# A change to a kernel

A Trainium2 kernel in raw Bass. Each change is traced through the code before it is run; then its result is given, and at the end why.

## The inputs

From the reference program:

~~~python
D_MODEL = 1024
BATCH = 1
SEQ = 256
DEPTH = 2
HEAD_DIM = 64
A_Q_HEADS = 8
A_KV_HEADS = 2
A_GROUP = A_Q_HEADS // A_KV_HEADS
WINDOW = 128
BLOCK = 128
ROPE_THETA = 500000.0
ROPE_DIM = HEAD_DIM // 4
A_WIDTH = A_Q_HEADS * HEAD_DIM
KV_WIDTH = A_KV_HEADS * HEAD_DIM
B_GROUPS = 8
B_GROUP_DIM = 64
B_WIDTH = B_GROUPS * B_GROUP_DIM
CHUNK = 128
EVEN_IN_WIDTH = A_WIDTH + 2 * KV_WIDTH + 2 * B_WIDTH
EVEN_MIX_WIDTH = A_WIDTH + B_WIDTH
POOL_WINDOWS = (2, 4, 8, 16)
POOL_GROUPS = len(POOL_WINDOWS)
POOL_WIDTH = D_MODEL
POOL_GROUP_DIM = POOL_WIDTH // POOL_GROUPS
MEM_LEN = 256
X_HEADS = 4
X_HEAD_DIM = D_MODEL // X_HEADS
N_EXPERTS = 16
N_EXPERT_GROUPS = 4
EXPERTS_PER_GROUP = N_EXPERTS // N_EXPERT_GROUPS
TOP_K = 2
D_EXPERT = D_MODEL // 2
ALPHA = (2.0 * DEPTH) ** 0.25
BETA = (8.0 * DEPTH) ** -0.25
LN_EPS = 1e-5
GRID_W = 64
CTX_LEN = 256
N_MIXERS = 3
Q_BLOCK = 128
ROPE_BASE = 10000.0
NORM_EPS = 1e-6
DIFF_DH = 64
DIFF_HEADS = D_MODEL // (2 * DIFF_DH)
def setup_inputs(seed=0):
    out = dict(first_inputs(seed))
    for name, value in second_inputs(seed + 1).items():
        if name != "x":
            out[name + "_2"] = value
    return out
def setup_inputs(seed=0):
    import zlib
    import numpy as np
    out = dict(_drawn_inputs(seed))
    spreads = {}
    factors = {'l0_sinks': 8.0,
     'l0_sgu_ln_b': 5.392,
     'ada_b_2': 3.25,
     'norm1_g_2': 8.0,
     'norm2_g_2': 6.848,
     'diff_q_norm_2': 8.0,
     'diff_k_norm_2': 8.0,
     'diff_lambda_q1_2': 64.0,
     'diff_lambda_k1_2': 64.0,
     'diff_lambda_q2_2': 8.0,
     'diff_lambda_k2_2': 8.0,
     'diff_subln_2': 8.0,
     'gqa_q_norm_2': 8.0,
     'gqa_k_norm_2': 8.0}
    for name, (base, spread) in spreads.items():
        noise = np.random.default_rng([zlib.crc32(name.encode()), seed]).standard_normal(out[name].shape)
        drawn = base * np.exp(spread * noise) if base else spread * noise
        out[name] = jnp.asarray(drawn.astype(out[name].dtype))
    for name, factor in factors.items():
        out[name] = (out[name] * factor).astype(out[name].dtype)
    return out
~~~

## The kernel

This version passes the check below. Parts that the changes do not touch are left out, as marked.

~~~python
from contextlib import ExitStack
import math
import numpy as np
import concourse.bass as bass
from concourse import mybir
F32 = mybir.dt.float32
F32R = mybir.dt.float32r
I32 = mybir.dt.int32
ACT = mybir.ActivationFunctionType
ALU = mybir.AluOpType
AXX = mybir.AxisListType.X
P = 128
TOK = 256
NT = TOK // P
D = 1024
KC = D // P
TILE = 2048
RAW, RING = 4, 4
# ... lines 19 to 35 left out
T_IOTA, T_FOLD = 384, 448
PAIR = dict(made=2, slots=2, gu=8, hidden=8, down=4, spread=2)
def gated_tiles(n_f):
    return n_f + n_f // 2
TOTAL = (2 * 24
         + 12 + 4 + gated_tiles(F_FFN // P) + 2
# ... lines 42 to 48 stand in the diff
MOE_AT = [N_MOD + 16 + gated_tiles(F_FFN // P) + 2 + 7 + 20]
MOE_AT.append(MOE_AT[0] + MOE_TILES + 5 + 20)
def by_vector(n):
    return n < N_MOD and n % 2 == 1 or any(0 <= n - at - 2 < MOE_TILES - 3 and n % 2 == at % 2 for at in MOE_AT)
def lo_count(n):
    mine = sum(by_vector(j) for j in range(n + 1))
    return (True, mine) if by_vector(n) else (False, n + 1 - mine)
class Count:
    STRIDE = dict(tile=LOOP_TILES, wb=8, gu=8)
# ... lines 58 to 61 left out
    def get(self, name):
        return self.n.get(name, 0)
    def add(self, name, k=1):
        self.n[name] = self.get(name) + k
    def at(self, name, offset=0):
# ... lines 67 to 70 left out
    def lo(self, n, moe):
# ... lines 72 to 76 left out
    def leave(self, iterations):
        self.i = None
        for name, stride in self.stride.items():
            gone = self.get(name) - self.entered.get(name, 0)
            assert gone in (0, stride), (name, gone)
# ... lines 82 to 85 left out
def build(nc, A, out):
    ctx = ExitStack()
    with ctx:
        def sb(name, shape, dt=F32):
            return ctx.enter_context(nc.sbuf_tensor(name, shape, dt))
        def sem(name):
            return ctx.enter_context(nc.semaphore(name))
        def dram(name, shape):
            return nc.dram_tensor(name, shape, F32, kind="Internal").ap()
        raw = sb("raw", [P, RAW, TILE])
        w_hi = sb("w_hi", [P, RING, TILE], F32R)
        w_lo = sb("w_lo", [P, RING, TILE], F32R)
        X = sb("X", [P, NT, D])
        at_hi = sb("at_hi", [P, KC, TOK], F32R)
        at_lo = sb("at_lo", [P, KC, TOK], F32R)
# ... lines 101 to 103 left out
        KT = sb("KT", [P, KC, 512])
        V = sb("V", [P, 4, D])
        QT = sb("QT", [P, KC, TOK])
        PB = sb("PB", [P, 4, 512])
        PT = sb("PT", [P, 2, 4, TOK])
        PRM = sb("PRM", [P, 2, D])
# ... lines 110 to 114 left out
        affA = sb("affA", [P, KC])
        bc = sb("bc", [P, B_COLS])
        rw = sb("rw", [P, KC, N_EXP])
        rw_hi = sb("rw_hi", [P, KC, N_EXP], F32R)
        rw_lo = sb("rw_lo", [P, KC, N_EXP], F32R)
        cond = sb("cond", [P, 2, KC])
        cond_hi = sb("cond_hi", [P, KC, 2], F32R)
        cond_lo = sb("cond_lo", [P, KC, 2], F32R)
# ... lines 123 to 133 left out
        PS = ctx.enter_context(nc.psum_tensor("PS", [P, 8, 512], F32))
        mods_d = dram("mods_d", (2, 12 * D))
        kd_d, vd_d = dram("kd_d", (P, KC, TOK)), dram("vd_d", (P, NT, D))
        kg_d, vg_d = dram("kg_d", (P, 2, TOK)), dram("vg_d", (P, NT, TOK))
        raw_landed = [sem(f"raw_landed{i}") for i in range(RAW)]
# ... lines 139 to 142 left out
        wb_full, wb_freed = sem("wb_full"), sem("wb_freed")
        y_freed = sem("y_freed")
# ... lines 145 to 171 left out
        out_done = sem("out_done")
        PBf = PB[:, :, :].rearrange("p a b -> p (a b)")
        KTf = KT[:, :, :].rearrange("p a b -> p (a b)")
        Vf = V[:, :, :].rearrange("p a b -> p (a b)")
        PTf = PT[:, :, :, :].rearrange("p a b c -> p (a b c)")
# ... lines 177 to 184 stand in the diff
        WT = QTf[:, 1024:2048].rearrange("p (g t) -> p g t", g=8)
        cbc = KTf.rearrange("p (e t) -> p e t", t=TOK)
        silu_buf = PBf[:, 0:512].rearrange("p (s t) -> p s t", s=2)
        he_buf = PBf[:, 512:1024].rearrange("p (s t) -> p s t", s=2)
        xe = [t[:, :, :].rearrange("p a (b s) -> p (a b) s", s=P) for t in (he_hi, he_lo)]
# ... lines 190 to 199 left out
        def gate_of(cnd, layer, part):
            lo = layer * 6 * D + part * D
            return mods_d[cnd:cnd + 1, lo:lo + D].rearrange("a d -> (a d)").partition_broadcast(P)
# ... lines 203 to 205 left out
        for part in (2, 5):
            prm_loads.append([(0, gate_of(1, 0, part))])
        prm_loads.append([(0, (A["l0_sgu_ln_g"], A["l0_sgu_ln_b"]))])
        for layer in (0, 1):
            for n in (1, 2, 3):
                prm_loads.append([(0, rowb(A[f"l{layer}_ln{n}_g"])), (1, rowb(A[f"l{layer}_ln{n}_b"]))])
        for layer in (0, 1):
            for part in (2, 5):
                prm_loads.append([(0, gate_of(0, layer, part))])
        ada = [A["ada_w_2"][i] for i in range(2)]
# ... lines 216 to 241 left out
        for layer, rows in enumerate(mod_rows):
            col0 = layer * 6 * D
            for buf, at, n in rows:
                loads.append((buf[0:2, at:at + n], bias[col0:col0 + n].partition_broadcast(2)))
                col0 += n
        assert len(loads) == N_COLIN + N_SETUP
        block = ctx.enter_context(nc.Block())
        @block.sync
        def _(sp):
            c = Count()
            def load(pieces, moe=False):
                n = c.get("tile")
                slot = n % RAW
                if n >= RAW:
                    vector, value = c.lo(n - RAW, moe)
                    sp.wait_ge(lo_done_v if vector else lo_done, value)
                for dst, src in pieces(raw[:, slot, :]):
                    sp.dma_start(dst, src).then_inc(raw_landed[slot], 16)
                c.add("tile")
            def cols512(w, n0):
                for h in range(2):
# ... lines 263 to 266 left out
                    load(pieces)
            def cols256(w, n0):
# ... lines 269 to 272 left out
                load(pieces)
            def gated(gate, up, down, n_f, moe=False):
                def gu(q, f):
                    def pieces(t):
                        v = t.rearrange("p (g k n) -> p g k n", g=2, n=P)
                        return [(v[:, g, :, :], w(q, f).rearrange("(k p) n -> p k n", p=P))
                                for g, w in enumerate((gate, up))]
                    load(pieces, moe)
                def dn(q, f):
# ... lines 282 to 284 left out
                    load(pieces, moe)
# ... lines 286 to 306 left out
            def moe(layer):
                g, u, dw = (A[f"l{layer}_e_{s}"] for s in ("gate", "up", "down"))
                nf = F_EXPERT // P
                def part(w):
                    return lambda q, f: w[q * 2 + f // nf, :, (f % nf) * P:(f % nf + 1) * P]
                def down(q, f):
                    return dw[q * 2 + f // nf, (f % nf) * P:(f % nf + 1) * P, :]
                assert c.get("tile") == MOE_AT[layer]
                gated(part(g), part(u), down, N_EXP * nf, True)
            def gemm(w, n0, n1):
                for n in range(n0, n1, 512):
                    cols512(w, n)
# ... lines 319 to 330 stand in the diff
            gemm(gqa_in, D, D + 512)
            for layer in range(2):
                if layer == 0:
                    gemm(A["l0_w_in"], 0, 1536)
                    cols256(A["l0_w_in"], 1536)
                else:
                    gemm(A["l1_w_in"], 0, D)
                    pw = A["l1_pool_w"].rearrange("g (c p) d -> p g c d", p=P)
                    load(lambda t: [(t.rearrange("p (g c d) -> p g c d", g=4, c=2)[:, :, j, :], pw[:, :, j, :])
                                    for j in range(2)])
                gemm(A[f"l{layer}_w_out"], 0, D)
                by256(A[f"l{layer}_xkv"], 0, D)
                gemm(A[f"l{layer}_xkv"], D, 2 * D)
                by256(A[f"l{layer}_xq"], 0, D)
                gemm(A[f"l{layer}_xo"], 0, D)
                moe(layer)
            gemm(diff_in, 0, 3 * D)
            gemm(diff_out, 0, D)
            ffn(0)
            gemm(gqa_in, 0, D + 512)
            gemm(gqa_out, 0, D)
            ffn(1)
            assert c.get("tile") == TOTAL
# ... lines 354 to 359 left out
        def _(pool):
            c = Count()
            def lo():
                n = c.get("tile")
                if not by_vector(n):
                    pool.wait_ge(hi_done, c.at("tile", 1))
                    nc.gpsimd.tensor_tensor(w_lo[:, n % RING, :], raw[:, n % RAW, :],
                                            w_hi[:, n % RING, :].bitcast(F32), ALU.subtract).then_inc(lo_done, 1)
                c.add("tile")
            def lo_until(end, head=0):
                for _ in range(head):
                    lo()
                loops = (end - c.get("tile")) // LOOP_TILES
                with pool.Fori(0, loops) as i:
                    c.enter(i)
                    for _ in range(LOOP_TILES):
                        lo()
                    c.leave(loops)
                while c.get("tile") < end:
                    lo()
            lo_until(N_MOD)
# ... lines 381 to 385 left out
        def _(pe):
            c = Count()
            def tile_wait(moe=False):
                vector, value = c.lo(c.get("tile"), moe)
# ... lines 390 to 395 left out
            def wb_wait():
                if c.get("wb") >= 4:
                    pe.wait_ge(wb_freed, c.at("wb", -3))
                bank = PS[:, 4 + c.get("wb") % 4, :]
                c.add("wb")
                return bank
            def y_wait(pairs=1):
                if c.get("y") + pairs > 2:
                    pe.wait_ge(y_freed, c.get("y") + pairs - 2)
                at = c.get("y")
                c.add("y", pairs)
                return at % 2
            def parts(dst, s_hi, s_lo, m_hi, m_lo, first, last):
                pe.matmul(dst, s_hi, m_hi, start=first, stop=False)
                pe.matmul(dst, s_hi, m_lo, start=False, stop=False)
                return pe.matmul(dst, s_lo, m_hi, start=False, stop=last)
            def at_wait():
                pe.wait_ge(wb_freed, c.at("wb"))
# ... lines 414 to 416 left out
            def to_at(src):
                for t in range(NT):
                    transpose_src()
                    for h in range(2):
                        bank = wb_wait()
# ... lines 422 to 426 left out
            def gemm(groups, width=512):
                for _ in range(groups):
                    pair = y_wait()
                    tiles = width * KC // TILE
                    for h in range(tiles):
                        hi, lo = tile_wait()
                        nk = KC // tiles
                        for kk in range(nk):
                            k = h * nk + kk
                            for t in range(NT):
                                ins = parts(PS[:, 2 * pair + t, 0:width],
                                            at_hi[:, k, t * P:(t + 1) * P], at_lo[:, k, t * P:(t + 1) * P],
                                            hi[:, kk * width:(kk + 1) * width], lo[:, kk * width:(kk + 1) * width],
                                            k == 0, k == KC - 1)
                        tile_end(ins)
            def gemm_t(tiles):
                for _ in range(tiles):
                    bank = wb_wait()
                    hi, lo = tile_wait()
                    for m in range(2):
                        for k in range(KC):
                            at = k * 256 + m * P
                            ins = parts(bank[:, m * TOK:(m + 1) * TOK], hi[:, at:at + P], lo[:, at:at + P],
                                        at_hi[:, k, :], at_lo[:, k, :], k == 0, k == KC - 1)
                    tile_end(ins)
            def gated(n_f, moe=False):
                pair = y_wait(2)
                def gu():
                    bank = wb_wait()
                    hi, lo = tile_wait(moe)
                    for g in range(2):
                        for k in range(KC):
                            at = (g * KC + k) * P
                            ins = parts(bank[:, g * TOK:(g + 1) * TOK], hi[:, at:at + P], lo[:, at:at + P],
                                        at_hi[:, k, :], at_lo[:, k, :], k == 0, k == KC - 1)
                    tile_end(ins)
                def dn(first, last):
                    c.add("gu", 2)
                    pe.wait_ge(he_ready, c.at("gu"))
                    hi, lo = tile_wait(moe)
                    f0 = (c.get("gu") - 2) % 4
                    for j in range(2):
                        for t in range(NT):
                            s_hi = he_hi[:, f0 + j, t * P:(t + 1) * P]
                            s_lo = he_lo[:, f0 + j, t * P:(t + 1) * P]
                            for n in range(2):
                                at = j * D + n * 512
                                ins = parts(PS[:, 2 * ((pair + n) % 2) + t, :], s_hi, s_lo, hi[:, at:at + 512],
                                            lo[:, at:at + 512], first and j == 0, last and j == 1)
# ... lines 476 to 479 left out
                def step(first=False):
                    gu()
                    gu()
                    dn(first, False)
# ... lines 484 to 492 left out
            def attention(n, s_groups, scores, n_chunks, pv):
                pe.wait_ge(y_freed, c.get("y"))
                pe.wait_ge(wb_freed, c.get("wb"))
                def transposed(i):
# ... lines 497 to 500 left out
                    bank = PS[:, 1 + 2 * (c.get("t") % 2), :]
# ... lines 502 to 507 left out
                base = c.get("t")
                for it in range(n + 3):
                    if it < n:
                        for g in range(s_groups):
                            bank = wb_wait()
# ... lines 513 to 515 left out
                    if 0 <= it - 3 < n:
                        pe.wait_ge(t_freed, base + it - 2)
                        pv(it - 3)
                pe.wait_ge(t_freed, c.get("t"))
            def o_bank():
                pair = y_wait()
                return PS[:, 2 * pair, :]
            def to_cols(srcs):
                for at in range(0, len(srcs), 4):
                    bank = wb_wait()
                    for j, s in enumerate(srcs[at:at + 4]):
                        ins = pe.transpose(bank[:, j * P:(j + 1) * P], s, ident[:, :])
                    ins.then_inc(wb_full, 1)
            pe.wait_ge(colin_landed, 16 * N_COLIN)
            bank = wb_wait()
            pe.transpose(bank[:, 0:C_ROWS], colin[0:C_ROWS, :], ident[0:C_ROWS, 0:C_ROWS]).then_inc(wb_full, 1)
            transpose_src()
            def mod_cols(layer):
# ... lines 534 to 547 stand in the diff
            def diff(path):
                nk = TOK * (1 + path)
                to_at(H)
                gemm(6)
                for t in range(NT):
                    transpose_src()
# ... lines 554 to 572 left out
                gemm(2)
                to_at(H)
                gated(F_FFN // P)
            def gqa_kv_cols(t, first):
                return [H[:, t, first + j * P:first + (j + 1) * P] for j in range(2)]
# ... lines 578 to 580 left out
            gemm(1)
# ... lines 582 to 584 left out
            def cross(layer):
                to_at(H)
                gemm_t(4)
                gemm(2)
# ... lines 589 to 608 left out
                pe.wait_ge(y_freed, c.get("y"))
                gemm(2)
            def moe(layer):
                to_at(X)
                bank = wb_wait()
                for k in range(KC):
                    ins = parts(bank[0:N_EXP, 0:TOK], rw_hi[:, k, :], rw_lo[:, k, :], at_hi[:, k, :], at_lo[:, k, :],
                                k == 0, k == KC - 1)
                ins.then_inc(wb_full, 1)
                transpose_src()
                bank = wb_wait()
# ... lines 620 to 624 left out
                bank = wb_wait()
                upto, ones = TAB[:, 256:384], TAB[:, 383:384].to_broadcast([P, P])
                for at, pairs in enumerate((((upto, 0),), ((ones, 0), (upto, 1)), ((ones, 0), (ones, 1)))):
                    for j, (w, t) in enumerate(pairs):
# ... lines 629 to 639 left out
            def experts_gathered(layer):
# ... lines 641 to 643 left out
                pair = y_wait(2)
                def y_bank(n, t):
                    return PS[:, 2 * ((pair + n) % 2) + t, :]
                def slots():
# ... lines 648 to 650 left out
                    for k in range(KC):
                        for t in range(NT):
                            ins = pe.matmul(PS[:, 6, k * SLOTS:(k + 1) * SLOTS], X[:, t, k * P:(k + 1) * P],
                                            onehot[:, p, t, 0:SLOTS], start=t == 0, stop=t == NT - 1)
                    ins.then_inc(g["x_full"], 1)
                    for t in range(NT):
                        pe.matmul(PS[:, 7, TOK:TOK + 1], onehot[:, p, t, :], rt[:, 10, t, 2 * p + 1:2 * p + 2],
                                  start=t == 0, stop=t == NT - 1)
                    for t in range(NT):
                        ins = pe.matmul(PS[:, 7, t * P:(t + 1) * P], onehot[:, p, t, :], ident[:, :], start=True, stop=True)
                    ins.then_inc(g["map_full"], 1)
                def gu():
                    n = q.get("gu")
                    hi, lo = tile_wait(True)
# ... lines 665 to 669 left out
                    for k in range(KC):
                        for w in (hi, lo):
                            ins = pe.matmul(PS[:, 4 + n % 2, 0:2 * P], xe[n // 4 % 2][:, k, :],
                                            w.rearrange("p (g k n) -> p g k n", g=2, n=P)[:, :, k, :],
                                            start=k == 0 and w is hi, stop=k == KC - 1 and w is lo)
                    tile_end(ins)
                    q.add("gu")
                def hidden():
# ... lines 678 to 680 left out
                    for j in range(2):
                        at = 2 * P + j * SLOTS
                        ins = pe.matmul(PS[:, 4 + n % 2, at:at + SLOTS], gu_rows[:, n % 2, j * P:(j + 1) * P],
                                        TAB[:, T_FOLD:T_FOLD + SLOTS], start=True, stop=True)
                    ins.then_inc(g["hidden_full"], 1)
                def down():
# ... lines 687 to 693 left out
                    hi, lo = tile_wait(True)
                    for j in range(2):
                        for m in range(2):
                            at = j * D + m * 512
                            for w in (hi, lo):
                                ins = pe.matmul(PS[:, 6 + m, :], hid[:, (2 * n + j) % 4, :], w[:, at:at + 512],
                                                start=n % 2 == 0 and j == 0 and w is hi,
                                                stop=n % 2 == 1 and j == 1 and w is lo)
                    tile_end(ins)
                def spread(last=False):
# ... lines 704 to 706 left out
                    for part in range(2):
                        for t in range(NT):
                            for m in range(2):
                                ins = pe.matmul(y_bank(m, t), slot_map[:, p, t * P:(t + 1) * P],
                                                o_parts[part][:, m * 512:(m + 1) * 512], start=False,
                                                stop=last and part == 1)
# ... lines 713 to 723 left out
                pe.wait_ge(wb_freed, c.get("wb"))
# ... lines 725 to 745 left out
                spread(last=True).then_inc(g["y_full"], 1)
                pe.sem_inc(wb_full, N_EXP // 2)
            def experts_dense():
                for e2 in range(N_EXP // 2):
                    bank = wb_wait()
# ... lines 751 to 757 left out
            for layer in range(2):
                to_at(X)
                if layer == 0:
# ... lines 761 to 787 left out
                    pe.wait_ge(y_freed, c.get("y"))
                    for t in range(NT):
                        transpose_src()
                        bank = wb_wait()
# ... lines 792 to 799 left out
                else:
# ... lines 801 to 803 left out
                    for j2 in range(4):
                        bank = wb_wait()
# ... lines 806 to 811 left out
                    hi, lo = tile_wait()
                    for g in range(4):
                        bank = wb_wait()
# ... lines 815 to 848 left out
            pe.wait_ge(y_freed, c.get("y"))
# ... lines 850 to 853 left out
        def _(act):
            c = Count()
            def split():
# ... lines 857 to 859 left out
                act.wait_ge(raw_landed[n % RAW], use if i is None else i * (32 * LOOP_TILES // RAW) + use)
# ... lines 861 to 863 left out
                nc.scalar.activation(w_hi[:, n % RING, :], raw[:, n % RAW, :], ACT.Copy).then_inc(hi_done, 1)
# ... lines 865 to 868 left out
            def tiles(n):
                for _ in range(n):
                    c.add("tile")
                    ahead()
# ... lines 873 to 876 left out
            def bank():
                b = PS[:, 4 + c.get("wb") % 4, :]
                c.add("wb")
                return b
# ... lines 881 to 929 left out
            def gated(n_f, moe):
                def gu():
# ... lines 932 to 941 left out
                    else:
                        act.wait_ge(wb_freed, c.at("wb"))
# ... lines 944 to 953 left out
                with act.Fori(0, loops) as i:
# ... lines 955 to 958 left out
                    assert c.get("split") - before[0] == LOOP_TILES
# ... lines 960 to 965 left out
            def attention(n, s_groups, nk, kind, scale, o_at=None, evac=None, chunks=None):
# ... lines 967 to 982 left out
                def copy_t(i):
# ... lines 984 to 986 left out
                    b = PS[:, 1 + 2 * ((c.get("t") - 1) % 2), :]
# ... lines 988 to 1005 left out
            def experts_gathered(layer):
# ... lines 1007 to 1009 left out
                def slots():
# ... lines 1011 to 1014 left out
                    nc.scalar.activation(xe[p][:, :, 0:SLOTS], PS[:, 6, :].rearrange("p (k s) -> p k s", k=KC), ACT.Copy)\
                        .then_inc(g["x_hi"], 1)
                    act.wait_ge(g["map_full"], q.at("slots"))
                    nc.scalar.activation(st[:, p, 0:1], PS[:, 7, TOK:TOK + 1], ACT.Copy)
                    nc.scalar.activation(slot_map[:, p, :], PS[:, 7, 0:TOK], ACT.Copy).then_inc(g["map_ready"], 1)
                def gu():
# ... lines 1021 to 1023 left out
                    nc.scalar.activation(gu_rows[:, n % 2, :], PS[:, 4 + n % 2, 0:2 * P], ACT.Copy).then_inc(g["gu_copied"], 1)
                    c.add("tile")
                    q.add("gu")
                def hidden():
# ... lines 1028 to 1030 left out
                    nc.scalar.activation(hid_silu[:, n % 2, :], PS[:, 4 + n % 2, 2 * P:2 * P + SLOTS], ACT.Silu)\
                        .then_inc(g["hidden_silu"], 1)
                def outputs():
# ... lines 1034 to 1036 left out
                    nc.scalar.activation(o_parts[0].rearrange("p (m n) -> p m n", m=2), PS[:, 6:8, :], ACT.Identity,
                                         scale=st[:, p, 0:1]).then_inc(g["o_hi"], 1)
                def step(m, first=False, last=False):
                    if m % 2 == 0 and not first:
# ... lines 1041 to 1043 left out
                    if m % 2 == 0 and not last:
# ... lines 1045 to 1054 left out
                step(0, first=True)
                steps, loops = steps_of(N_EXP * F_EXPERT // P)
                with act.Fori(0, loops) as i:
# ... lines 1058 to 1062 left out
                    assert c.get("split") - before == LOOP_TILES
# ... lines 1064 to 1066 left out
                for m in range(1 + 4 * loops, steps):
                    step(m, last=m == steps - 1)
# ... lines 1069 to 1073 left out
            def o_bank():
                b = PS[:, 2 * (c.get("y") % 2), :]
                c.add("y")
                return b
            def shifts(cnd, layer, norm):
                first = cnd * 48 + 24 * norm
                return modcol[:, layer, first:first + 8]
            def rms():
                for t in range(NT):
                    stat()
                    nc.scalar.activation(H[:, t, D:2 * D], X[:, t, :], ACT.Square, accum_out=ms[:, t:t + 1]).then_inc(act_step, 1)
                    c.add("own")
                    act.wait_ge(act_step, 1 + c.get("own"))
                    nc.scalar.activation(ms[:, 2 + t:3 + t], ms[:, t:t + 1], ACT.Sqrt, scale=1.0 / D, bias=ms[:, 4:5])\
                        .then_inc(stat_done, 1)
            for dst, src in loads[:N_COLIN]:
                act.dma_start(dst, src, allow_slow_non_contiguous=True).then_inc(colin_landed, 16)
            for _ in range(2):
                split()
            c.add("full")
            act.wait_ge(wb_full, 1)
            b = bank()
# ... lines 1096 to 1102 stand in the diff
                for buf, at, n in mod_rows[layer]:
                    act.dma_start(mods_d[:, col0:col0 + n], buf[0:2, at:at + n]).then_inc(mod_out, 16)
                    col0 += n
            def mod_from_dram(layer):
                act.wait_ge(mod_out, (32, 80)[layer])
                for cnd in range(2):
                    act.dma_start(mod_staged[layer][48 * cnd:48 * cnd + 48, :], mods_rows[layer, cnd]).then_inc(mod_in, 16)
            tiles(4)
            act.wait_ge(setup_landed, 16 * N_SETUP)
            hi_of(rw_hi[:, :, :], rw[:, :, :])
            tiles(N_MOD // 2 - 4)
            mod_to_dram(0)
            mod_from_dram(0)
            tiles(4)
            rms()
            stat()
            nc.scalar.activation(lam[:, 0:2], lam[:, 0:2], ACT.Exp).then_inc(stat_done, 1)
            tiles(N_MOD // 2 - 4)
            mod_to_dram(1)
            plain(1)
            def heads(n):
                root(hs[:, 1, 0:NT * n])
            def diff(path):
                nk = TOK * (1 + path)
                if path:
                    act.dma_start(KT[:, :, 0:TOK], kd_d).then_inc(kv_in, 16)
# ... lines 1129 to 1136 left out
                for _ in range(4):
                    tiles(2)
                    heads(8)
                tiles(4)
# ... lines 1141 to 1154 left out
                tiles(4)
# ... lines 1156 to 1167 left out
            tiles(2)
# ... lines 1169 to 1183 left out
            for layer in range(2):
                to_at()
                if layer == 0:
# ... lines 1187 to 1190 left out
                    tiles(7)
# ... lines 1192 to 1206 left out
                else:
                    c.add("y", 2)
                    act.dma_start(V[:, 0:2, :], A["c_band"]).then_inc(tab_landed, 16)
                    tiles(4)
# ... lines 1211 to 1213 left out
                    tiles(1)
# ... lines 1215 to 1220 left out
                act.dma_start(H[:, :, 0:D], A["mem"][0].rearrange("(t p) d -> p t d", p=P)).then_inc(x_landed, 16)
                prm()
                c.add("y", 2)
                tiles(4)
                to_at()
                norm()
                c.add("wb", 4)
                c.add("y", 2)
                tiles(8)
                to_at()
                c.add("wb", 4)
                tiles(4)
# ... lines 1233 to 1236 left out
                tiles(4)
# ... lines 1238 to 1257 left out
                assert c.get("split") == split_to
# ... lines 1259 to 1268 left out
            for n in range(3):
                tiles(2)
# ... lines 1271 to 1275 left out
            tiles(4)
# ... lines 1277 to 1282 left out
        def _(dve):
# ... lines 1284 to 1288 left out
            def freed(ins):
                ins.then_inc(wb_freed, 1)
                dve.wait_ge(wb_freed, c.at("wb"))
            def y_done(ins):
                ins.then_inc(y_freed, 1)
                c.add("y")
                dve.wait_ge(y_freed, c.get("y"))
# ... lines 1296 to 1298 left out
            def bank():
                b = PS[:, 4 + c.get("wb") % 4, :]
                c.add("wb")
                return b
            def hi_wait():
                c.add("hi")
                dve.wait_ge(hi_evac, c.get("hi"))
# ... lines 1306 to 1310 left out
            def lo_tile(n):
                assert by_vector(n)
                value = n + 1
                dve.wait_ge(hi_done, value if c.i is None else c.i * LOOP_TILES + value)
                lo_of(w_lo[:, n % RING, :], raw[:, n % RAW, :], w_hi[:, n % RING, :]).then_inc(lo_done_v, 1)
# ... lines 1316 to 1328 left out
            def tiles(n):
                c.add("tile", n)
                dve.wait_ge(tile_used, c.get("tile"))
            def ybank(pair, t):
                return PS[:, 2 * (pair % 2) + t, :]
            def to_at(A8=None, B8=None):
# ... lines 1335 to 1355 left out
                def lo(j):
# ... lines 1357 to 1359 left out
                    lo_of(at_lo[sl], banks[j], at_hi[sl]).then_inc(wb_freed, 1)
                    dve.wait_ge(wb_freed, freed_before + j + 1)
# ... lines 1362 to 1389 left out
            def residual_add(per_pair):
                for p in range(2):
# ... lines 1392 to 1394 left out
                    for t in range(NT):
                        x = X[:, t, p * 512:(p + 1) * 512]
                        ins = dve.scalar_tensor_tensor(x, x, ALPHA, ybank(pair, t), ALU.mult, ALU.add)
                        if t == NT - 1:
                            ins.then_inc(y_freed, 1)
# ... lines 1400 to 1404 left out
            def residual_gate(per_pair, to_rms=True):
                prm_wait()
                order = [(p, t) for p in range(2) for t in range(NT)] if per_pair else [(p, t) for t in range(NT) for p in range(2)]
                first, gated_by, last_of_pair = c.get("y"), {}, {p: max(j for j, o in enumerate(order) if o[0] == p) for p in range(2)}
                seen = set()
                for j in range(len(order) + 1):
                    if j < len(order):
# ... lines 1412 to 1417 left out
                        if j == last_of_pair[p]:
                            ins.then_inc(y_freed, 1)
# ... lines 1420 to 1446 left out
            def affine_of(cnd, layer, norm):
                first = cnd * 48 + (0 if norm == 0 else 24)
# ... lines 1449 to 1452 left out
            def y_to(dsts, width=512, per=2):
                pair = c.get("y")
                tiles(per)
                for t in range(NT):
                    ins = dve.tensor_copy(dsts[t], ybank(pair, t)[:, 0:width])
                    if t == NT - 1:
                        ins.then_inc(y_freed, 1)
# ... lines 1460 to 1463 left out
            def settled():
                dve.wait_ge(dve_step, c.get("step"))
                dve.wait_ge(stat_ready, c.get("ask"))
                dve.wait_ge(y_freed, c.get("y"))
            def head_norm(n, dh, at, gain, signal=False, first=0, nt=NT):
                v = H[:, first:first + nt, at:at + n * dh].rearrange("p t (h d) -> p t h d", h=n)
# ... lines 1470 to 1494 left out
            def cols_out(dst):
# ... lines 1496 to 1498 left out
                freed(dve.tensor_copy(dst, b[:, 0:n * P].rearrange("p (k t) -> p k t", k=n)))
            def gated(n_f, moe):
                def gu(e):
# ... lines 1502 to 1508 left out
                    freed(dve.tensor_tensor(h, silu_buf[:, f % 2, :], b[:, TOK:2 * TOK], ALU.mult))
# ... lines 1510 to 1523 left out
                if moe:
                    lo_tile(c.get("tile") + 2)
# ... lines 1526 to 1539 left out
            def attention(n, s_groups, nk, kind, scale, o_at, o_evac):
                t0 = c.get("t")
                def m(i):
                    w = nk(i)
                    for g in range(s_groups):
# ... lines 1545 to 1547 left out
                        if kind == "sink":
# ... lines 1549 to 1552 left out
                            dve.scalar_tensor_tensor(p, b[:, 0:w], 0.125, TAB[:, 256 - w:256], ALU.mult, ALU.add)\
                                .then_inc(wb_freed, 1)
                            dve.wait_ge(wb_freed, c.get("wb"))
# ... lines 1556 to 1561 left out
                def norm(i):
# ... lines 1563 to 1565 left out
                    if kind == "diff":
                        s0, s1 = st[:, (2 * i) % 8, :], st[:, (2 * i + 1) % 8, :]
                        p0, p1 = PB[:, 2 * (i % 2), 0:w], PB[:, 2 * (i % 2) + 1, 0:w]
                        dve.reciprocal(s0[:, 3:4], s0[:, 1:2]).then_inc(wb_freed, 1)
                        dve.reciprocal(s1[:, 2:3], s1[:, 1:2]).then_inc(wb_freed, 1)
                        dve.wait_ge(wb_freed, c.get("wbn") + 2)
# ... lines 1572 to 1580 left out
                    else:
                        dve.reciprocal(s[:, 3:4], s[:, 1:2]).then_inc(wb_freed, 1)
                        c.add("wbn")
                        dve.wait_ge(wb_freed, c.get("wbn"))
                    dve.tensor_scalar(p, p, s[:, 3:4], None, ALU.mult).then_inc(p_ready, 1)
                c.n["wbn"] = c.get("wb")
# ... lines 1587 to 1604 left out
            freed(dve.tensor_copy(col[:, :], bank()[:, 0:C_ROWS]))
            hi_wait()
            ready(lo_of(cond_lo[:, :, :], cond[:, :, :].rearrange("p c k -> p k c"), cond_hi[:, :, :]))
            lo_tile(1)
            lo_tile(3)
            dve.wait_ge(setup_landed, 16 * N_SETUP)
            def mod_cols(layer):
                full()
                freed(dve.tensor_copy(modcol[:, layer, :], bank()[:, 0:96]))
                dve.wait_ge(wb_freed, c.get("wb"))
            def lambda_column():
                for j in range(2):
                    l0 = B_LAM + 128 * j
                    D1(dve.tensor_tensor(bc[:, l0:l0 + 64], bc[:, l0:l0 + 64], bc[:, l0 + 64:l0 + 128], ALU.mult))
                    D1(dve.tensor_reduce(lam[:, j:j + 1], bc[:, l0:l0 + 64], AXX, ALU.add))
                ask(dve.tensor_scalar(lam[:, 3:4], lam[:, 0:1], 1.0, None, ALU.mult))
                done()
# ... lines 1622 to 1635 stand in the diff
                    hi_wait()
                    D1(lo_of(rw_lo[:, :, :], rw[:, :, :], rw_hi[:, :, :]))
                if j == MOD_COLS_AT:
                    mod_cols(0)
            def diff(path):
# ... lines 1641 to 1663 left out
                dve.wait_ge(wb_freed, c.get("wb"))
# ... lines 1665 to 1672 left out
                dve.wait_ge(y_freed, c.get("y"))
                for t in range(NT):
                    head_norm(8, P, 0, B_SUB, signal=True, first=t, nt=1)
# ... lines 1676 to 1688 left out
            tiles(2)
            for t in range(NT):
                D1(dve.tensor_copy(H[:, t, 0:256], ybank(y_to_split, t)[:, 0:256]))
                ins = dve.tensor_copy(V[:, t, 0:256], ybank(y_to_split, t)[:, 256:512])
                if t == NT - 1:
                    ins.then_inc(y_freed, 1)
# ... lines 1695 to 1701 left out
            dve.wait_ge(wb_freed, c.get("wb"))
            dve.wait_ge(y_freed, c.get("y"))
            ask(dve.tensor_copy(hs[:, 0, 0:1], hs[:, 0, 0:1]))
            def cross(layer):
# ... lines 1706 to 1711 left out
                for j in range(4):
                    tiles(1)
                    freed(dve.tensor_copy(KT[:, 2 * j:2 * j + 2, 0:TOK], bank().rearrange("p (k t) -> p k t", k=2)))
# ... lines 1715 to 1717 left out
                for j in range(4):
                    tiles(1)
                    freed(dve.tensor_copy(QT[:, 2 * j:2 * j + 2, :], bank().rearrange("p (k t) -> p k t", k=2)))
# ... lines 1721 to 1737 left out
            def router():
                full()
                freed(dve.tensor_copy(PBf[0:N_EXP, 0:TOK], bank()[0:N_EXP, 0:TOK]))
# ... lines 1741 to 1748 left out
                freed(dve.tensor_tensor(R(1), b, small(0).to_broadcast([P, NT, N_EXP]), ALU.subtract))
                dve.wait_ge(wb_freed, c.get("wb"))
# ... lines 1751 to 1775 left out
                freed(dve.tensor_reduce(rt[:, 0, 0, 0:1], b[:, NT * N_EXP:(NT + 1) * N_EXP], AXX, ALU.max))
                dve.wait_ge(wb_freed, c.get("wb"))
# ... lines 1778 to 1865 left out
            def experts_dense():
# ... lines 1867 to 1869 left out
                dve.wait_ge(wb_freed, c.get("wb"))
# ... lines 1871 to 1884 left out
            for layer in range(2):
# ... lines 1886 to 1890 left out
                if layer == 0:
# ... lines 1892 to 1932 left out
                    dve.wait_ge(wb_freed, c.get("wb"))
# ... lines 1934 to 1955 left out
                    for t in range(NT):
# ... lines 1957 to 1960 left out
                        dve.wait_ge(wb_freed, c.get("wb"))
# ... lines 1962 to 2004 left out
            for t in range(NT):
                D1(dve.tensor_copy(H[:, t, D:D + 256], ybank(pair, t)[:, 0:256]))
                ins = dve.tensor_copy(V[:, 2 + t, 0:256], ybank(pair, t)[:, 256:512])
                if t == NT - 1:
                    ins.then_inc(y_freed, 1)
# ... lines 2010 to 2019 left out
            dve.wait_ge(wb_freed, c.get("wb"))
# ... lines 2021 to 2079 left out
~~~

## The check

Each version is built for the chip and then run in the instruction-level simulator with its race detector on. The run must end, and the outputs must be finite and agree with the reference within bounds. A version can fail by a data race, a semaphore race, a deadlock, NaN or inf, wrong values, a read of memory that it has not written, or a refusal by the build. The simulator fills memory that was never written with NaN and refuses most reads of bytes that still belong to an earlier tile. The race detector takes semaphore waits and drains, with what follows from them, as order. Queue order serves between TensorE's matmuls and transposes, except in the row-tile case below; on another engine it does not order a compute instruction's write after an earlier compute instruction's read, whatever the distance. It also counts as data races, when nothing orders them, two engines on one PSUM bank and 32-partition quadrant, reads included; two matmuls from different row tiles of one tiling mode into one bank and quadrant; and two Pool instructions in which different Q7 cores both read or both write the same 16 partitions, the cores being counted from each operand's start partition. A wait on an engine's compute instruction covers its earlier compute instructions. Most reads of SBUF or PSUM bytes last written under another tensor's name are refused, padding included.

## Change 1, to the kernel above

~~~diff
--- before.py
+++ after.py
@@ -42,7 +42,8 @@
          + 7 + 5 + 2 * (4 + 8 + 4 + 4 + gated_tiles(N_EXP * F_EXPERT // P))
          + 12 + 4 + gated_tiles(F_FFN // P)
          + 6 + 4 + gated_tiles(F_FFN // P))
-MOD_COLS_AT = 20
+MOD_PARTS = 6
+MOD_COLS_AT = 4
 N_MOD = 48
 MOE_TILES = gated_tiles(N_EXP * F_EXPERT // P)
 LAYER_TILES = 4 + 4 + 4 + 4 + 4 + MOE_TILES
@@ -177,8 +178,9 @@
         PRMf = PRM[:, :, :].rearrange("p a b -> p (a b)")
         rtf = rt[:, :, :, :].rearrange("p a b c -> p (a b c)")
         mod_rows = [[(KTf, 0, 4096), (Vf, 0, 2048)], [(Vf, 2048, 2048), (PTf, 0, 2048), (PRMf, 0, 2048)]]
-        mod_groups = [buf[0:2, at + g * 512:at + (g + 1) * 512] for layer in mod_rows for buf, at, n in layer
-                      for g in range(n // 512)]
+        mod_parts = [buf[0:2, at + g * TILE:at + (g + 1) * TILE] for layer in mod_rows for buf, at, n in layer
+                     for g in range(n // TILE)]
+        assert len(mod_parts) == MOD_PARTS
         mod_staged = [QT[0:96, 0, 0:P], rtf[0:96, 0:P]]
         QTf = QT[:, :, :].rearrange("p a b -> p (a b)")
         sgu_raw = KTf[:, 2048:3072].rearrange("p (g s) -> p g s", g=8)
@@ -319,12 +321,18 @@
             def by256(w, n0, n1):
                 for n in range(n0, n1, 256):
                     cols256(w, n)
-            gemm(ada[0], 0, RAW * 256)
+            def modulation(layer, part, first, last):
+                for k in range(first, last):
+                    load(lambda t: [(t[64 * j:64 * j + 64, :],
+                                     ada[layer][k * P + 64 * j:k * P + 64 * j + 64, part * TILE:(part + 1) * TILE])
+                                    for j in range(2)])
+            modulation(0, 0, 0, RAW)
             for dst, src in loads[N_COLIN:]:
                 sp.dma_start(dst, src, allow_slow_non_contiguous=True).then_inc(setup_landed, 16)
             sp.dma_start(X[:, :, :], A["ctx_2"][0].rearrange("(t p) d -> p t d", p=P)).then_inc(x_landed, 16)
-            gemm(ada[0], RAW * 256, 6 * D)
-            gemm(ada[1], 0, 6 * D)
+            modulation(0, 0, RAW, KC)
+            for part in range(1, MOD_PARTS):
+                modulation(part // 3, part % 3, 0, KC)
             gemm(diff_in, 0, 3 * D)
             gemm(diff_out, 0, D)
             ffn(0)
@@ -534,14 +542,19 @@
                 pe.wait_ge(mod_in, 32 * (layer + 1))
                 bank = wb_wait()
                 pe.transpose(bank[:, 0:96], mod_staged[layer], ident[0:96, 0:96]).then_inc(wb_full, 1)
-            for j in range(len(mod_groups)):
-                bank = wb_wait()
-                for h in range(2):
+            for j in range(MOD_PARTS):
+                if j % 2:
+                    y_wait(2)
+                    base = 0
+                else:
+                    pe.wait_ge(wb_freed, c.get("wb"))
+                    c.add("wb", 4)
+                    base = 4
+                for k in range(KC):
                     hi, lo = tile_wait()
-                    for kk in range(4):
-                        k = 4 * h + kk
-                        ins = parts(bank[0:2, :], cond_hi[:, k, :], cond_lo[:, k, :], hi[:, kk * 512:(kk + 1) * 512],
-                                    lo[:, kk * 512:(kk + 1) * 512], k == 0, k == KC - 1)
+                    for n in range(4):
+                        ins = parts(PS[0:2, base + n, :], cond_hi[:, k, :], cond_lo[:, k, :], hi[:, n * 512:(n + 1) * 512],
+                                    lo[:, n * 512:(n + 1) * 512], k == 0, k == KC - 1)
                     tile_end(ins)
                 if j == MOD_COLS_AT:
                     mod_cols(0)
@@ -1096,7 +1109,8 @@
             nc.scalar.activation(cond[:, :, :], b[:, 0:16].rearrange("p (c k) -> p c k", c=2), ACT.Silu).then_inc(act_step, 1)
             act.wait_ge(act_step, 1)
             hi_of(cond_hi[:, :, :], cond[:, :, :].rearrange("p c k -> p k c"))
-            c.add("wb", 24)
+            c.add("wb", 4 * (MOD_PARTS // 2))
+            c.add("y", 2 * (MOD_PARTS // 2))
             def mod_to_dram(layer):
                 stat()
                 col0 = layer * 6 * D
@@ -1622,14 +1636,24 @@
                 D1(dve.tensor_tensor(lam[:, 2:3], lam[:, 1:2], lam[:, 0:1], ALU.subtract))
                 D1(dve.tensor_scalar(lam[:, 2:3], lam[:, 2:3], -LAMBDA_INIT, None, ALU.add))
                 D1(dve.tensor_scalar(bc[:, B_SUB:B_SUB + 128], bc[:, B_SUB:B_SUB + 128], 1.0 - LAMBDA_INIT, None, ALU.mult))
-            for j, group in enumerate(mod_groups):
-                if 0 < j < len(mod_groups) - 1:
-                    lo_tile(2 * j + 3)
-                tiles(2)
-                freed(dve.tensor_tensor(group, group, bank()[0:2, :], ALU.add))
-                if j % 12 == 11:
+            for j, part in enumerate(mod_parts):
+                for k in range(0, KC, 2):
+                    n = j * KC + k
+                    if 0 < n < N_MOD - 2:
+                        lo_tile(n + 3)
+                    tiles(2)
+                rows = part.rearrange("p (b n) -> p b n", b=4)
+                if j % 2:
+                    dve.tensor_tensor(rows, rows, PS[0:2, 0:4, :], ALU.add).then_inc(y_freed, 2)
+                    c.add("y", 2)
+                    dve.wait_ge(y_freed, c.get("y"))
+                else:
+                    dve.tensor_tensor(rows, rows, PS[0:2, 4:8, :], ALU.add).then_inc(wb_freed, 4)
+                    c.add("wb", 4)
+                    dve.wait_ge(wb_freed, c.get("wb"))
+                if j % 3 == 2:
                     ask(dve.tensor_copy(hs[:, 0, 0:1], hs[:, 0, 0:1]))
-                if j == 13:
+                if j == 3:
                     dve.wait_ge(x_landed, 16)
                     rms_to_h()
                     lambda_column()
~~~

### Trace

1. The hunks in order.
 - Constants: `MOD_PARTS = 6`, and `MOD_COLS_AT` goes from 20 to 4, now counted in parts.
 - `mod_parts` replaces `mod_groups`: 2048-column slices of KTf, Vf, PTf and PRMf on partitions 0:2.
 - SP: weight tiles become 128 rows by 2048 columns, in two 64-partition DMAs.
 - PE: each part uses four banks, 4-7 when j is even (wb_freed) and 0-3 when j is odd (y_freed).
 - ACT: the counts become wb += 12 and y += 6.
 - DVE: one add per part; `ask` moves to j % 3 == 2, and the rms/lambda block moves from j == 13 to j == 3.

2. Do the part slices match the columns? Layer 0 gives KTf 0, KTf 2048 and Vf 0; layer 1 gives Vf 2048, PTf 0 and PRMf 0. That is six, so the assertion holds. The biases were loaded in `mod_rows` order with `col0` advancing, so part p of a layer is columns p*2048 onward. SP's `part // 3, part % 3` agrees. Readers of these bytes come after `dve.wait_ge(setup_landed, 16 * N_SETUP)`. Closed.

3. Are the tile counts and landing counts kept? SP issues 4 + 4 + 5*8 = 48 tiles, which is N_MOD. Each tile posts two DMA increments of 16 on its slot, 32 in all, which matches `32 * LOOP_TILES // RAW` on ACT. The lambda is consumed inside `load`, so the late binding of k does no harm. Partitions 64j to 64j+63 cover all 128. Closed.

4. Are the PE accumulation groups sound? For k = 0 the first of the three matmuls in each bank has start. Banks base+0 to base+3 hold one group each, and the next start in a bank comes only after the part's last matmul. The Trainium skill's PSUM page says start clears one bank on the written quadrants, so interleaving the four banks is harmless. The contraction is cond[:, k, :] against rows k*128 onward, and tile k holds exactly those rows. Closed.

5. Are the banks handed over in order?
 - Colin makes wb = 1. Part 0 waits wb_freed >= 1, then wb = 5. Part 2 waits 5, then wb = 9. Part 4 waits 9, then wb = 13.
 - DVE raises wb_freed by 4 after each even part: 5, 9, 13.
 - `mod_cols(0)` then waits `c.at("wb", -3)` = 10, which only the jump to 13 satisfies. PE's bank is 4 + 13 % 4 = 5, and DVE's count gives 5 as well.
 - Odd parts: part 1 needs no wait on y; part 3 waits y_freed >= 2; part 5 waits 4. DVE raises it to 2, 4, 6.
 - ACT's 12 keeps the residue of 24 mod 4, and y = 6 keeps the pair at 0.
 No bank is shared by two engines at once, because the DVE read waits tile_used for the whole part. Closed.

6. Is the DVE add legal? Input 0 and the output are the same SBUF elements, [2, 4, 512]; input 1 is one PSUM operand of four banks on the same partitions. Only one tensor comes from PSUM, as the Trainium skill's PSUM page requires. Closed.

7. Does DVE's lo work keep its ring? n = 2, 4, ..., 44 yields lo_tile 5 to 47, each odd tile once after 1 and 3. lo_tile(n+3) overwrites the w_lo slot of tile n-1, and DVE already waited tile_used >= n. Closed for overwriting. The call does wait hi_done >= n + 4, so ACT must be that far ahead; this is followed next.

8. Do ACT's stops still match DVE's? ACT runs `tiles(4)`, `tiles(N_MOD // 2 - 4)`, reaching 24, then `mod_to_dram(0)`, whose `stat()` needs the first ask. DVE asks after part 2, at 24 tiles. lo_tile(25) at n = 22 needs hi_done >= 26, so ACT must be at least two splits ahead at count 24. If each `ahead()` splits once, the two `split()` calls before any `tiles` give that lead. Closed for layer 0's output.

9. Next stop: ACT runs `tiles(4)` to 28, then `rms()`, whose first act is `stat()` for the next ask. Before the change DVE served it at j == 13, after 14 groups of 2 = 28 tiles, exactly ACT's 28. Now `if j == 3` stands after all of part 3, at 32 tiles. ACT's `tiles(4)` is not touched. Can tiles 28 to 31 be split while ACT stands at count 28?

10. The lead decides. `tiles` calls `ahead()` once per tile. The body of `ahead` is left out. The printed start is exactly two splits before the first `tiles`, and the Fori assertion of LOOP_TILES splits per LOOP_TILES tiles keeps the lead constant there. With one split per call, ACT has split tiles 0 to 29 at count 28, so hi_done = 30. Only a lead of four, the whole ring, would give 32.

11. Run part 3 with hi_done = 30.
 - n = 24: lo_tile(27) needs 28, passes; tile_used reaches 26.
 - n = 26: lo_tile(29) needs 30, passes; tile_used reaches 28.
 - n = 28: lo_tile(31) waits hi_done >= 32.
 ACT raises hi_done only by further splits, which come after `rms()` and the lambda Exp. `rms()` waits for DVE's ask in `rms_to_h()`, which lies behind lo_tile(31) and `tiles(2)` twice. PE can use tiles 28 and 29 at most and then waits for tile 30. So DVE waits on ACT and ACT on DVE.

12. Could a spare ask free ACT? The ask at j == 2 is taken by `mod_to_dram(0)`. `mod_from_dram` takes none, and no other ask is printed between parts 2 and 3. `lambda_column`'s ask also comes after `rms_to_h()`. No escape is visible.

13. The later stops: `mod_cols(0)` after part 4 needs mod_in 32, which ACT issues before its `tiles(4)`; the last ask comes at 48 tiles, matching ACT's count of 48. Both are in step.

14. Weighing: data, banks, semaphore totals and operands close. The moved rms/lambda block does not: it lies four tiles beyond ACT's stop while the printed start gives a lead of two. The one reservation is the unseen body of `ahead`, which would need a lead of four. The forecast is a deadlock in part 3, with DVE at lo_tile(31) and ACT at `stat()` in `rms()`.

Verdict before the run: it deadlocks (chance of passing: 21 in 100).

### Result

The version deadlocked.

~~~text
DeadlockException: Deadlock detected!
simulate(): machine quiescent with 51 timeline(s) still parked — deadlock:
  core 0 I-13455: parked on SemWait { wait: SyncWait { sync_type: semaphore, id: 117, ant_name: Some("stat_ready"), wait_mode: sem_ge_imm, wait_value: Some(2), wait_reg: None }, receive_overhead_ns: 8 }
  core 0 I-16089: parked on SemWait { wait: SyncWait { sync_type: semaphore, id: 104, ant_name: Some("hi_done"), wait_mode: sem_ge_imm, wait_value: Some(34), wait_reg: None }, receive_overhead_ns: 7 }
  core 0 I-1610: parked on SemWait { wait: SyncWait { sync_type: semaphore, id: 104, ant_name: Some("hi_done"), wait_mode: sem_ge_reg, wait_value: None, wait_reg: Some("Pool_tmp_1607") }, receive_overhead_ns: 35 }
  core 0 I-178: parked on SemWait { wait: SyncWait { sync_type: semaphore, id: 105, ant_name: Some("lo_done"), wait_mode: sem_ge_imm, wait_value: Some(17), wait_reg: None }, receive_overhead_ns: 0 }
[cut]
~~~

## Trying a fix

Steps 9 and 11 found this. `stat_ready` >= 2 is ACT's wait in `rms()`; `hi_done` >= 34 is DVE's in `lo_tile(33)`, so the lead is four, not step 10's two. ACT must pass 32 tiles before `rms()`, leaving 16 afterwards. The message is cut.

~~~diff
--- before.py
+++ after.py
@@ -1128,9 +1128,9 @@
             mod_to_dram(0)
             mod_from_dram(0)
-            tiles(4)
+            tiles(8)
             rms()
             stat()
             nc.scalar.activation(lam[:, 0:2], lam[:, 0:2], ACT.Exp).then_inc(stat_done, 1)
-            tiles(N_MOD // 2 - 4)
+            tiles(N_MOD // 2 - 8)
             mod_to_dram(1)
             plain(1)
~~~

At count 32 the lead of four gives `hi_done` 36, so `lo_tile(33)` passes and DVE reaches `rms_to_h()` after part 3. ACT's total stays 24 + 8 + 16 = 48, where the last ask stands. PE needs nothing from `rms()` to finish part 3. The remaining risk is a later fault hidden so far, in the `y` counts, `mod_cols(0)` or left-out lines; the printed counts agree, so passing is likely. Chance of passing: 83 in 100.

The patched version passed the check.

The pass confirms that ACT's stop at 28 was the fault and that the later counts hold; the patched version was not run on a chip. The patch cures it and gives up nothing of the change. "ACT must pass 32 tiles" is too strong: with the lead of four, 30 give `hi_done` 34. The "`hi_done` 36" rests on the left-out `ahead`. Running DVE's `rms_to_h()` block after n = 26 would be another place, untested.

## Why change 1 failed

The rule is in the code: at each stop of ACT, the splits already made must cover every `hi_done` value that DVE waits for before the ask that frees ACT. Before the change both stood at 28 tiles, and DVE's last lo call ahead of `rms_to_h()`, `lo_tile(29)`, wanted only 30 splits.

A chip would likely hang too (not run): the Trainium skill's hang page lists unsatisfiable semaphore waits as a cause of hangs.

The trace in hindsight. The forecast of a deadlock was right, by the right cause; step 9 decided it.

Step 10 is false: "so hi_done = 30". DVE had passed `lo_tile(31)`, so the value was at least 32.

Step 11 is false where it stops DVE at "n = 28: lo_tile(31) waits hi_done >= 32": the stop is one trip later, at n = 30. Its "PE can use tiles 28 and 29 at most" is false as well: tiles 30 and 31 can be made ready too, and PE stops at tile 32.

Step 14's "DVE at lo_tile(31)" falls with it. So does its escape, "would need a lead of four": four gives `hi_done` 32 and still deadlocks, because the trip at n = 30 calls `lo_tile(33)`, which wants 34. The trace left that call out.

Step 10 guessed the left-out body of `ahead`. The result settles that reservation.

To carry over. When a change regroups tiles and moves a hand-over between engines, recount each engine's tile count at every such stop, and run every trip up to the hand-over against the split lead.
